# Broadcasting the per-token inverse norms (FFN and memory) across partitions with TensorE transposes in place of diagonal-matrix products

A Trainium2 kernel in raw Bass, reviewed for correctness before it was run.

## The reference

~~~python
import jax, jax.numpy as jnp
from jax import lax
import numpy as np
D_MODEL = 1024
BATCH = 1
SEQ = 256
DEPTH = 2
ATT_HEADS = 4
D_ATT = D_MODEL // 2
ATT_DV = D_ATT // ATT_HEADS
ATT_DK = ATT_DV // 2
CC_CH = D_MODEL // 4
CC_GROUPS = 4
CC_K = 31
SC_CH = D_MODEL // 4
SC_K = 3
D_MIX = D_ATT + CC_CH + SC_CH
Q_COLS = ATT_HEADS * 2 * ATT_DK
K_COLS = ATT_HEADS * 2 * ATT_DK
V_COLS = ATT_HEADS * ATT_DV
CC_COLS = 2 * CC_CH
SC_COLS = 3 * SC_CH
D_IN = Q_COLS + K_COLS + V_COLS + CC_COLS + SC_COLS
D_FF = ((8 * D_MODEL // 3 + 255) // 256) * 256
MEM_LEN = 256
XA_HEADS = 4
XA_HD = D_MODEL // XA_HEADS
Q_BLOCK = 128
EPS = 1e-6
kernel_name = "hymba_style_diffattn_conformer_shortconv_hybrid"
def rms_norm(x, g):
    xf = x.astype(jnp.float32)
    y = xf * lax.rsqrt(jnp.mean(xf * xf, axis=-1, keepdims=True) + EPS)
    return (y * g.astype(jnp.float32)).astype(x.dtype)
def layer_norm(x, g, b):
    xf = x.astype(jnp.float32)
    mu = jnp.mean(xf, axis=-1, keepdims=True)
    var = jnp.mean(jnp.square(xf - mu), axis=-1, keepdims=True)
    y = (xf - mu) * lax.rsqrt(var + EPS)
    return (y * g.astype(jnp.float32) + b.astype(jnp.float32)).astype(x.dtype)
def swiglu(h, w_gate, w_up, w_down):
    return (jax.nn.silu(h @ w_gate) * (h @ w_up)) @ w_down
def causal_depthwise_conv(u, w):
    k_w, c = w.shape
    return lax.conv_general_dilated(
        u, w[:, None, :].astype(u.dtype), window_strides=(1,), padding=[(k_w - 1, 0)],
        dimension_numbers=("NWC", "WIO", "NWC"), feature_group_count=c)
def diff_attention(q, k, v, lam, slopes):
    b, t = q.shape[0], q.shape[1]
    n_blocks = t // Q_BLOCK
    kpos = jnp.arange(t)
    scale = ATT_DK ** -0.5
    def block(i):
        start = i * Q_BLOCK
        qb = lax.dynamic_slice_in_dim(q, start, Q_BLOCK, axis=1)
        s = jnp.einsum("bqhcd,bkhcd->bhcqk", qb, k).astype(jnp.float32) * scale
        dist = (start + jnp.arange(Q_BLOCK))[:, None] - kpos[None, :]
        bias = -slopes[:, None, None] * dist.astype(jnp.float32)[None]
        s = jnp.where((dist >= 0)[None, None, None], s + bias[None, :, None], -jnp.inf)
        p = jax.nn.softmax(s, axis=-1)
        a = p[:, :, 0] - lam * p[:, :, 1]
        return jnp.einsum("bhqk,bkhd->bqhd", a.astype(v.dtype), v)
    out = lax.map(block, jnp.arange(n_blocks))
    return jnp.moveaxis(out, 0, 1).reshape(b, t, ATT_HEADS, ATT_DV)
def setup_inputs(seed: int = 0) -> dict:
    key = jax.random.key(seed)
    ks = iter(jax.random.split(key, 40))
    def nrm(shape, scale):
        return jax.random.normal(next(ks), shape, jnp.float32) * scale
    def gain(shape):
        return 1.0 + nrm(shape, 0.02)
    L, D, F = DEPTH, D_MODEL, D_FF
    return {
        "x": nrm((BATCH, SEQ, D), 1.0),
        "mem": nrm((BATCH, MEM_LEN, D), 1.0),
        "ffn1_norm": gain((L, D)),
        "ffn1_w_gate": nrm((L, D, F), D ** -0.5),
        "ffn1_w_up": nrm((L, D, F), D ** -0.5),
        "ffn1_w_down": nrm((L, F, D), F ** -0.5),
        "mix_norm": gain((L, D)),
        "w_in": nrm((L, D, D_IN), D ** -0.5),
        "lam_q1": nrm((L, ATT_DK), 0.1),
        "lam_k1": nrm((L, ATT_DK), 0.1),
        "lam_q2": nrm((L, ATT_DK), 0.1),
        "lam_k2": nrm((L, ATT_DK), 0.1),
        "diff_subln": gain((L, ATT_DV)),
        "cc_dw": nrm((L, CC_K, CC_CH), CC_K ** -0.5),
        "cc_dw_b": nrm((L, CC_CH), 0.01),
        "cc_ln_g": gain((L, CC_CH)),
        "cc_ln_b": nrm((L, CC_CH), 0.01),
        "sc_dw": nrm((L, SC_K, SC_CH), SC_K ** -0.5),
        "w_out": nrm((L, D_MIX, D), D_MIX ** -0.5),
        "xa_norm": gain((L, D)),
        "mem_norm": gain((L, D)),
        "xa_wq": nrm((L, D, XA_HEADS * XA_HD), D ** -0.5),
        "xa_wkv": nrm((L, D, 2 * XA_HEADS * XA_HD), D ** -0.5),
        "xa_wo": nrm((L, XA_HEADS * XA_HD, D), D ** -0.5),
        "ffn2_norm": gain((L, D)),
        "ffn2_w_gate": nrm((L, D, F), D ** -0.5),
        "ffn2_w_up": nrm((L, D, F), D ** -0.5),
        "ffn2_w_down": nrm((L, F, D), F ** -0.5),
        "final_norm": gain((D,)),
    }
def reference(x, mem, ffn1_norm, ffn1_w_gate, ffn1_w_up, ffn1_w_down, mix_norm, w_in,
              lam_q1, lam_k1, lam_q2, lam_k2, diff_subln, cc_dw, cc_dw_b, cc_ln_g, cc_ln_b,
              sc_dw, w_out, xa_norm, mem_norm, xa_wq, xa_wkv, xa_wo, ffn2_norm, ffn2_w_gate,
              ffn2_w_up, ffn2_w_down, final_norm):
    b, t, _ = x.shape
    slopes = 2.0 ** (-8.0 * jnp.arange(1, ATT_HEADS + 1, dtype=jnp.float32) / ATT_HEADS)
    for l in range(DEPTH):
        x = x + 0.5 * swiglu(rms_norm(x, ffn1_norm[l]), ffn1_w_gate[l], ffn1_w_up[l], ffn1_w_down[l])
        z = rms_norm(x, mix_norm[l]) @ w_in[l]
        zq, zk, zv, zc, zs = jnp.split(
            z, np.cumsum([Q_COLS, K_COLS, V_COLS, CC_COLS])[:].tolist(), axis=-1)
        lam_init = 0.8 - 0.6 * float(np.exp(-0.3 * l))
        lam = (jnp.exp(jnp.sum(lam_q1[l].astype(jnp.float32) * lam_k1[l].astype(jnp.float32)))
               - jnp.exp(jnp.sum(lam_q2[l].astype(jnp.float32) * lam_k2[l].astype(jnp.float32)))
               + lam_init)
        q = zq.reshape(b, t, ATT_HEADS, 2, ATT_DK)
        k = zk.reshape(b, t, ATT_HEADS, 2, ATT_DK)
        v = zv.reshape(b, t, ATT_HEADS, ATT_DV)
        o_att = diff_attention(q, k, v, lam, slopes)
        o_att = (rms_norm(o_att, diff_subln[l]) * (1.0 - lam_init)).reshape(b, t, D_ATT)
        ca, cg = jnp.split(zc, 2, axis=-1)
        u = ca * jax.nn.sigmoid(cg)
        u = causal_depthwise_conv(u, cc_dw[l]) + cc_dw_b[l]
        o_cc = jax.nn.silu(layer_norm(u, cc_ln_g[l], cc_ln_b[l]))
        gb, gc, hs = jnp.split(zs, 3, axis=-1)
        o_sc = gb * causal_depthwise_conv(gc * hs, sc_dw[l])
        x = x + jnp.concatenate([o_att, o_cc, o_sc], axis=-1) @ w_out[l]
        hq = (rms_norm(x, xa_norm[l]) @ xa_wq[l]).reshape(b, t, XA_HEADS, XA_HD)
        kv = rms_norm(mem, mem_norm[l]) @ xa_wkv[l]
        mk, mv = jnp.split(kv.reshape(b, MEM_LEN, 2, XA_HEADS, XA_HD), 2, axis=2)
        mk, mv = mk[:, :, 0], mv[:, :, 0]
        s = jnp.einsum("bqhd,bmhd->bhqm", hq, mk).astype(jnp.float32) * (XA_HD ** -0.5)
        p = jax.nn.softmax(s, axis=-1).astype(mv.dtype)
        o = jnp.einsum("bhqm,bmhd->bqhd", p, mv).reshape(b, t, XA_HEADS * XA_HD)
        x = x + o @ xa_wo[l]
        x = x + 0.5 * swiglu(rms_norm(x, ffn2_norm[l]), ffn2_w_gate[l], ffn2_w_up[l], ffn2_w_down[l])
    return rms_norm(x, final_norm)
_drawn_inputs = setup_inputs
def setup_inputs(seed=0):
    import zlib
    import numpy as np
    out = dict(_drawn_inputs(seed))
    spreads = {}
    factors = {'ffn1_norm': 3.739,
     'lam_q1': 3.103,
     'lam_k2': 2.801,
     'diff_subln': 4.854,
     'cc_dw_b': 7.347,
     'cc_ln_g': 6.607,
     'cc_ln_b': 8.0,
     'xa_norm': 8.0,
     'mem_norm': 8.0,
     'ffn2_norm': 6.05,
     'final_norm': 2.745}
    for name, (base, spread) in spreads.items():
        noise = np.random.default_rng([zlib.crc32(name.encode()), seed]).standard_normal(out[name].shape)
        drawn = base * np.exp(spread * noise) if base else spread * noise
        out[name] = __import__('jax').numpy.asarray(drawn.astype(out[name].dtype))
    for name, factor in factors.items():
        out[name] = (out[name] * factor).astype(out[name].dtype)
    return out
~~~

## The kernel before

This version passed the check below.

Parts that the change does not touch are left out, as marked.

~~~python
from contextlib import ExitStack
import concourse.bass as bass
from concourse import mybir
F32 = mybir.dt.float32
F32R = mybir.dt.float32r
BF16 = mybir.dt.bfloat16
ALU = mybir.AluOpType
ACT = mybir.ActivationFunctionType
AX_X = mybir.AxisListType.X
P = 128
EPS = 1e-6
NORMS = ("ffn1_norm", "mix_norm", "xa_norm", "ffn2_norm", "mem_norm")
D, T, L, F = 1024, 256, 2, 2816
HEADS, DK, DV = 4, 64, 128
CC, KC, KS = 256, 31, 3
XH, XD = 4, 256
KD = D // P
TT = T // P
N = 512
CF = P
STEPS = F // CF
LAST = STEPS - 1
BLOCK = 2048
RING = 3 * BLOCK
LOADS = 16
SLOTS_H = 4
OUT_ORDER = (3, 2, 0, 1)
AHEAD = 0
PIECES = ((0, 4),)
FFN_BLOCKS = 3 * STEPS
MIDDLE = 11 + 8 + 4 + 4 + 4
NB = 2 * FFN_BLOCKS + MIDDLE
NIN, NKV, NOUT, NQ, NO = 13, 8, 4, 6, 4
X_PARTS = ((0, 1), (1, 2), (2, 4), (4, 6), (6, 8))
# ... lines 35 to 63 left out
RING_BLOCKS = [((l,) + name, width) for l in range(L) for name, width in layer_blocks(l)]
INDEX = {name: i for i, (name, width) in enumerate(RING_BLOCKS)}
# ... lines 66 to 74 left out
PLACE, BEFORE = ring_places()
TRANSFERS = [2 if (name[1] == "q" and name[2] >= 4) or (name[1] == "in" and name[2] in (7, 8)) or (
# ... lines 77 to 79 left out
A_PAIR = (1, 0, 2, 3)
A_CC, A_SC, A_ATT = 0, 2, 4
C_GAIN = 0
C_SUB = C_GAIN + 8 * len(NORMS)
C_CCW = C_SUB + 1
C_CCB = C_CCW + 2 * KC
C_LNG = C_CCB + 2
C_LNB = C_LNG + 2
C_SCW = C_LNB + 2
C_LAM = C_SCW + 2 * KS
C_INIT = C_LAM + 4 * DK
C_REST = C_INIT + 1
NPAR = C_REST + 1
K_ID = 0
K_MEAN = K_ID + P
K_DIST = K_MEAN + P
NCONST = K_DIST + TT * T
MASKED = 1e30
# ... lines 98 to 107 left out
def hymba_kernel(nc, x_d, mem_d, memT_d, w_d, par_d, const_d, fin_d, out_d):
    ctx = ExitStack()
    with ctx:
        def sb(name, shape, dt=F32):
            return ctx.enter_context(nc.sbuf_tensor(name, shape, dt))
        def sem(name):
            return ctx.enter_context(nc.semaphore(name))
        def overlay(first, second):
            with nc.sbuf_tensor(*first) as early:
                pass
            return early, ctx.enter_context(nc.sbuf_tensor(*second))
# ... lines 119 to 127 left out
        m_hi, m_lo = m[:, :, 0, :], m[:, :, 1, :]
        hT_hi = sb("hT_hi", [P, SLOTS_H, T], F32R)
        hT_lo = sb("hT_lo", [P, SLOTS_H, T], F32R)
        const = sb("const", [P, NCONST])
        ident = const[:, K_ID:K_ID + P]
        mean_w = const[:, K_MEAN:K_MEAN + P]
        par = sb("par", [P, NPAR])
        half = sb("half", [P, 8])
# ... lines 136 to 141 left out
        var = sb("var", [P, TT])
        rinv = sb("rinv", [P, TT])
        ssm = sb("ssm", [P, TT])
        rmem = sb("rmem", [P, TT])
        junk = sb("junk", [P, D], BF16)
        zqk, vx_lo = overlay(("zqk", [P, 2, TT, N], F32), ("vx_lo", [P, TT, D], F32R))
        qk_hi = sb("qk_hi", [P, 2 * HEADS, T], F32R)
        mean_r = sb("mean_r", [P, P], F32R)
        hq_hi, hq_lo = m_hi, m_lo
        p_hi, p_lo = hT_hi, hT_lo
        scratch = zqk[:, :, :, :].rearrange("p a t n -> p (a t n)")
        tail = scratch[:, 0:2 * T].rearrange("p (b t) -> p b t", b=2)
        gu = scratch[:, 2 * T:4 * T].rearrange("p (b t) -> p b t", b=2)
        sg = scratch[:, 4 * T:5 * T]
        hT = scratch[:, 5 * T:6 * T]
        diag_hi, diag_lo = hT_hi[:, SLOTS_H - 1, :], hT_lo[:, SLOTS_H - 1, :]
        rinv_bc = scratch[:, 7 * T:8 * T]
        v_sb = sb("v_sb", [P, TT, N])
        u_sb = sb("u_sb", [P, TT, CC])
        gbc = sb("gbc", [P, TT, N])
        gch = sb("gch", [P, TT, CC])
        sig = sb("sig", [P, TT, CC])
        u_pad = sb("u_pad", [P, 2, KC - 1 + T])
        s_pad = sb("s_pad", [P, 2, KS - 1 + T])
        gbT = sb("gbT", [P, 2, T])
        on_sb = sb("on_sb", [P, TT, HEADS, DV])
        acc = sb("acc", [P, 2, T])
        acc2 = sb("acc2", [P, 2, T])
# ... lines 170 to 177 left out
        sq = sig
        std = sb("std", [P, T])
        s_sb = gbc
        s_groups = (gbc[:, :, :], zqk[:, 0, :, :], zqk[:, 1, :, :])
# ... lines 182 to 205 left out
        GG = ctx.enter_context(nc.psum_tensor("G", [P, 4, N], F32))
        G = [GG[:, i, :] for i in range(4)]
        DD = ctx.enter_context(nc.psum_tensor("D", [P, 4, N], F32))
        DB = [DD[:, i, :] for i in range(4)]
# ... lines 210 to 216 left out
        s_fing = sem("final_gain_loaded")
        s_par = sem("params_loaded")
        s_mraw = sem("memT_loaded")
        s_out = sem("out_stored")
        w_in = [sem(f"w_loaded{i}") for i in range(LOADS)]
        s_hi = sem("w_hi_ready")
        s_lo = sem("w_lo_ready")
        s_blk = sem("block_multiplied")
        s_init = sem("constants_set")
        s_zero = sem("zeros_set")
        s_rmem = sem("rmem_ready")
        s_ssm = sem("ssm_ready")
        s_mdiag = sem("rmem_diag_ready")
        s_mbc = sem("rmem_in_psum")
        s_mrbc = sem("rmem_broadcast")
        s_xup = sem("x_updated")
        s_half = sem("first_half_summed")
        s_xT = sem("xT_in_psum")
        s_ahi = sem("a_hi_ready")
        s_alo = sem("a_lo_ready")
        s_ssq = sem("ssq_ready")
        s_first = sem("first_tile_squares_ready")
        s_rinv = sem("rinv_ready")
        s_diag = sem("diag_ready")
        s_bc = sem("rinv_in_psum")
        s_rbc = sem("rinv_broadcast")
        s_tail = sem("tail_copied")
        s_sum = sem("gate_up_summed")
        s_gu = sem("gate_up_scaled")
        s_silu = sem("silu_ready")
        s_h = sem("h_ready")
        s_hhi = sem("hT_hi_ready")
        s_hlo = sem("hT_lo_ready")
        s_piece = sem("last_piece_summed")
        s_end = sem("last_x_updated")
        s_sqr = sem("last_squares_ready")
# ... lines 253 to 259 left out
        conv_pe = signals("conv_pe", ["uT", "sT", "gbT", "mean", "var"])
        conv_act = signals("conv_act", ["sig", "uT", "gbc", "sT", "gbT", "sc0", "acchi", "schi", "sqhi", "std",
                                        "cchi"])
        conv_dve = signals("conv_dve", ["u", "gch", "sc", "acc", "acclo", "sq", "sclo", "sqlo", "norm", "cclo"])
# ... lines 264 to 272 left out
        SCALE = DK ** -0.5
        XSCALE = XD ** -0.5
        GROUPS = ((0, 0, 4), (1, 0, 2), (1, 2, 2))
        SLOPES = [2.0 ** (-8.0 * (h + 1) / HEADS) for h in range(HEADS)]
# ... lines 277 to 286 left out
        LAST_STAGES = ("ffn1", "out", "o", "ffn2")
        FACTORS = (0.5, 1.0, 1.0, 0.5)
        ENDS = ((0, 0, N), (0, N, D), (1, 0, N), (1, N, D))
# ... lines 290 to 297 left out
        def col(c):
            return par[:, c:c + 1]
        def tok(t):
            return slice(t * P, (t + 1) * P)
        def xT(k, q):
# ... lines 303 to 308 left out
        STORED = ((0, 0, N), (0, N, D), (1, 0, 3 * P), (1, 3 * P, D))
# ... lines 310 to 313 left out
        def load_first_x(engine, t):
            engine.dma_start(x[:, t, x_columns(0)], x_d[tok(t), x_columns(0)]).then_inc(s_x[0], 16)
        def load_x(engine, p):
            w = x_columns(p)
# ... lines 318 to 320 left out
        K_BANKS = (DD[:, 2:4, :], GG[:, 0:2, :])
        def pair(bank):
            return bank[:, :].rearrange("p (k t) -> p k t", k=2)
        HQ = (GG[:, 0:2, :], GG[:, 2:4, :], DD[:, 0:2, :], DD[:, 2:4, :])
        XA_S = G
        XA_PT = (G[2], G[3], G[0], G[1])
        XA_O = G
        S_BANKS = (DD[:, 0:2, :], GG[:, 0:2, :], GG[:, 2:4, :])
        Q_BANKS = (GG[:, 2:4, :], GG[:, 0:2, :])
        AT, PV = DB[0], DB[1]
        MEAN, VAR = G[2], G[3]
        block = ctx.enter_context(nc.Block())
        @block.sync
        def _(sp):
# ... lines 335 to 399 left out
            for i in (0, 1, 3):
                t, lo, hi = STORED[i]
                sp.wait_ge(s_fin[i], 1)
                sp.dma_start(out_d[tok(t), lo:hi], y[:, t, lo:hi]).then_inc(s_out, 16)
            sp.wait_ge(s_out, 2 * 16 * TT)
        @block.gpsimd
        def _(pool):
# ... lines 407 to 424 left out
            def norm(l, phase):
# ... lines 426 to 429 left out
                pool.drain()
                rsqrt(rinv[:, :], var[:, :], var[:, :], TT).then_inc(s_rinv, 1)
            for l in range(L):
                norm(l, 0)
                pool.drain()
                if l == 0:
                    pool.wait_ge(s_ssm, 1)
                    rsqrt(rmem[:, :], ssm[:, :], var[:, :], TT).then_inc(s_rmem, 1)
                    pool.drain()
                norm(l, 1)
# ... lines 440 to 457 left out
        def _(act):
            A = nc.scalar.activation
            def split_block(i):
                if BEFORE[i]:
                    act.wait_ge(s_blk, BEFORE[i])
                act.wait_ge(w_in[i % LOADS], landed(i))
                A(w_hi[:, part(i)], w_raw[:, part(i)], ACT.Copy).then_inc(s_hi, 1)
            def split(l, stage, n):
                split_block(INDEX[l, stage, n] if stage[:3] == "ffn" else INDEX[l, stage, 0] + n)
            def a_hi_part(q, ks):
                for k in ks:
# ... lines 469 to 471 left out
                    elif k >= 6:
                        act.wait_ge(s_alo, 8 * q + k - 1)
                    A(a_hi[:, k, :], xT(k, q), ACT.Copy, scale=gain(NORMS[q % 4], k)).then_inc(s_ahi, 1)
            def squares(q, n):
                for t in range(TT):
# ... lines 477 to 523 left out
                split(0, "ffn1", ("gu", 3, 0, 4))
            def copy_tail(l, f, c):
                act.wait_ge(s_blk, gu_end(l, f, c))
                A(tail[:, :, :], GG[:, 2 * (c % 2):2 * (c % 2) + 2, T:], ACT.Copy).then_inc(s_tail, 1)
            def silu(l, f, c):
                act.wait_ge(s_gu, chunk(l, f, c))
                A(sg[:, :], gu[:, 0, :], ACT.Silu).then_inc(s_silu, 1)
            def hidden_hi(l, f, c):
                act.wait_ge(s_h, chunk(l, f, c))
                A(hT_hi[:, c % SLOTS_H, :], hT[:, :], ACT.Copy).then_inc(s_hhi, 1)
            def broadcast(l, f):
                act.wait_ge(s_bc, 2 * l + f + 1)
                A(rinv_bc[:, :], DB[0][:, 0:T], ACT.Copy, scale=float(CC)).then_inc(s_rbc, 1)
            def memory_hi(l, k):
                act.wait_ge(s_mraw, 16 * l + 16)
                act.wait_ge(s_par, 16 * l + 16)
                A(m_hi[:, k, :], m_raw[:, k, :], ACT.Copy, scale=gain("mem_norm", k)).then_inc(s_mhi, 1)
            def memory_squares(t):
                act.drain()
                act.wait_ge(s_mem, 16)
                last = A(junk[:, :], vx[:, t, :], ACT.Square, scale=D ** -0.5, accum_out=ssm[:, t:t + 1])
                if t == TT - 1:
                    last.then_inc(s_ssm, 1)
            def ffn(l, f):
                stage = f"ffn{f + 1}"
# ... lines 549 to 581 left out
            def mixer(l):
                def q_hi(ch):
                    act.wait_ge(s_blk, INDEX[l, "in", 0] + 8 + ch)
                    A(qk_hi[:, 2 * ch:2 * ch + 2, :], Q_BANKS[ch][:, :, 0:T], ACT.Copy
                      ).then_inc(att_act.sem, att_act.one(f"q{ch}"))
                norm_start(4 * l + 1)
                split(l, "in", 4)
                split(l, "in", 5)
                act.wait_ge(s_rinv, l * 4 + 2)
                act.wait_ge(s_blk, INDEX[l, "in", 0] + 4)
                for t in range(TT):
                    last = A(sig[:, t, :], G[t][:, CC:2 * CC], ACT.Sigmoid, scale=rinv[:, t:t + 1])
                last.then_inc(conv_act.sem, conv_act.one("sig"))
                split(l, "in", 6)
                act.wait_ge(conv_pe.sem, conv_pe.at(l, "uT"))
                A(u_pad[:, :, KC - 1:], DB[0][:, :].rearrange("p (c t) -> p c t", c=2), ACT.Copy
                  ).then_inc(conv_act.sem, conv_act.one("uT"))
                if l == 0:
                    act.wait_ge(s_mbc, 1)
                    A(rmem_bc[:, :], DB[3][:, 0:T], ACT.Copy, scale=float(CC)).then_inc(s_mrbc, 1)
                split(l, "in", 7)
                act.wait_ge(s_blk, INDEX[l, "in", 0] + 6)
                for t in range(TT):
                    last = A(gbc[:, t, :], G[2 + t][:, :], ACT.Copy, scale=rinv[:, t:t + 1])
                last.then_inc(conv_act.sem, conv_act.one("gbc"))
                split(l, "in", 8)
                split(l, "in", 9)
                q_hi(0)
                act.wait_ge(conv_pe.sem, conv_pe.at(l, "sT"))
                A(s_pad[:, :, KS - 1:], DB[1][:, :].rearrange("p (c t) -> p c t", c=2), ACT.Copy
                  ).then_inc(conv_act.sem, conv_act.one("sT"))
                act.wait_ge(conv_pe.sem, conv_pe.at(l, "gbT"))
                A(gbT[:, :, :], DB[2][:, :].rearrange("p (c t) -> p c t", c=2), ACT.Copy
                  ).then_inc(conv_act.sem, conv_act.one("gbT"))
                act.drain()
                for c in range(2):
                    last = A(accs[:, c, :], s_pad[:, c, 0:T], ACT.Copy, scale=col(C_SCW + c * KS))
                last.then_inc(conv_act.sem, conv_act.one("sc0"))
                split(l, "in", 10)
# ... lines 621 to 624 left out
                for t in range(TT):
                    last = A(zqk[:, 1, t, :], G[2 + t][:, :], ACT.Copy, scale=rinv[:, t:t + 1])
                last.then_inc(att_act.sem, att_act.one("k"))
                split(l, "kv", 0)
# ... lines 629 to 638 left out
                A(elam[:, :], lam2[:, :], ACT.Exp).then_inc(att_act.sem, att_act.one("elam"))
                act.wait_ge(s_rmem, 1)
                def exp(g):
                    t, _, n = GROUPS[g]
                    W = P * (t + 1)
# ... lines 644 to 690 left out
                act.wait_ge(conv_dve.sem, conv_dve.at(l, "acc"))
                A(a_hi[:, A_ATT, :], halves_sum[:, 0, :], ACT.Copy).then_inc(conv_act.sem, conv_act.one("acchi"))
                split(l, "kv", 6)
                act.wait_ge(att_pool.sem, att_pool.at(l, "ro0"))
# ... lines 695 to 698 left out
                act.wait_ge(conv_dve.sem, conv_dve.at(l, "sc"))
                A(a_hi[:, A_SC:A_SC + 2, :], accs[:, :, :], ACT.Copy).then_inc(conv_act.sem, conv_act.one("schi"))
                act.wait_ge(conv_dve.sem, conv_dve.at(l, "sq"))
                A(a_hi[:, A_ATT + 2, :], halves_sum[:, 1, :], ACT.Copy).then_inc(conv_act.sem, conv_act.one("sqhi"))
                v_hi(2)
                aT_copy(2)
                split(l, "out", 0)
                act.wait_ge(conv_pe.sem, conv_pe.at(l, "var"))
                A(std[:, :], VAR[:, 0:T], ACT.Sqrt, bias=eps[:, 0:1]).then_inc(conv_act.sem, conv_act.one("std"))
                split(l, "out", 1)
                o_copy(1)
# ... lines 710 to 712 left out
                act.drain()
                A(a_hi[:, A_CC:A_CC + 2, :], sq[:, :, :], ACT.Copy).then_inc(conv_act.sem, conv_act.one("cchi"))
                v_hi(3)
                def o_hi(t):
                    act.wait_ge(att_pe.sem, att_pe.at(l, f"oT{t}"))
                    A(a_hi[:, A_ATT:, tok(t)], G[2 + t][:, :].rearrange("p (h t) -> p h t", h=HEADS), ACT.Copy,
                      scale=gsub[:, 0:1]).then_inc(att_act.sem, att_act.one(f"oT{t}"))
                split(l, "out", 2)
                o_hi(0)
# ... lines 722 to 727 left out
            def cross(l):
# ... lines 729 to 731 left out
                def hq_hi_part(h):
                    if h == 0:
                        act.wait_ge(xa_pe.sem, xa_pe.at(l, "q0"))
                    else:
                        act.wait_ge(s_blk, INDEX[l, "q", 0] + 3 + h)
                    A(hq_hi[:, 2 * h:2 * h + 2, :], HQ[h][:, :, 0:T], ACT.Copy).then_inc(xa_act.sem, xa_act.one(f"hq{h}"))
                def exp(h):
                    act.wait_ge(xa_dve.sem, xa_dve.at(l, f"max{h}"))
# ... lines 740 to 747 left out
                def oT_hi(h):
                    act.wait_ge(xa_pe.sem, xa_pe.at(l, f"pv{h}"))
                    A(a_hi[:, 2 * h:2 * h + 2, :], pair(XA_O[h]), ACT.Copy).then_inc(xa_act.sem, xa_act.one(f"oT{h}"))
                hq_hi_part(0)
                hq_hi_part(1)
# ... lines 753 to 786 left out
            def scaled(i):
                t, lo, hi = STORED[i]
                act.wait_ge(s_recip, t + 1)
                act.wait_ge(s_gained, t + 1)
                A(y[:, t, lo:hi], y[:, t, lo:hi], ACT.Copy, scale=rinv[:, t:t + 1]).then_inc(s_fin[i], 1)
            for p, (t, lo, hi) in enumerate(ENDS):
                act.drain()
# ... lines 794 to 804 left out
            t, lo, hi = STORED[2]
            act.dma_start(out_d[tok(t), lo:hi], y[:, t, lo:hi]).then_inc(s_out, 16)
        @block.vector
        def _(dve):
            V = nc.vector
# ... lines 810 to 815 left out
            def a_lo_part(q, ks):
                for k in ks:
                    dve.wait_ge(s_ahi, 8 * q + k + 1)
                    V.scalar_tensor_tensor(a_lo[:, k, :], xT(k, q), gain(NORMS[q % 4], k),
                                           a_hi[:, k, :].bitcast(F32), ALU.mult, ALU.subtract).then_inc(s_alo, 1)
            def x_update(n, factor):
                for t in range(TT):
# ... lines 823 to 835 left out
            def first_norm():
# ... lines 837 to 863 left out
                a_lo_part(0, range(*parts[4]))
                part_of(5, 0)
                a_lo_part(0, range(*parts[5]))
                part_of(4, 1)
                first_tile_squares(1)
                dve.wait_ge(s_mean, 16)
                V.tensor_copy(mean_r[:, :], mean_w)
                part_of(5, 1)
                split(0, "ffn1", ("gu", 2, 0, 2))
                split(0, "ffn1", ("gu", 2, 2, 4))
                pair_sum(0, 0, 0)
                dve.wait_ge(s_id, 1)
                rinv_diag(0, 0)
                split(0, "ffn1", ("gu", 2, 4, 8))
                pair_scale(0, 0, 0)
                hidden(0, 0, 0)
                split(0, "ffn1", ("down", 0))
                hidden_lo(0, 0, 0)
                split(0, "ffn1", ("gu", 3, 0, 4))
            def rinv_diag(l, f):
                dve.wait_ge(s_rinv, 4 * l + 3 * f + 1)
                for t in range(TT):
                    V.tensor_scalar(diag_hi[:, tok(t)], ident, rinv[:, t:t + 1], None, ALU.mult)
                dve.drain()
                for t in range(TT):
                    last = V.scalar_tensor_tensor(diag_lo[:, tok(t)], ident, rinv[:, t:t + 1], diag_hi[:, tok(t)].bitcast(F32),
                                                  ALU.mult, ALU.subtract)
                last.then_inc(s_diag, 1)
            def pair_sum(l, f, c):
                dve.wait_ge(s_tail, chunk(l, f, c))
                V.tensor_tensor(gu[:, :, :], GG[:, 2 * (c % 2):2 * (c % 2) + 2, 0:T], tail[:, :, :], ALU.add
                                ).then_inc(s_sum, 1)
            def pair_scale(l, f, c):
                if c == 0:
                    dve.wait_ge(s_rbc, 2 * l + f + 1)
                dve.drain()
                V.tensor_tensor(gu[:, :, :], gu[:, :, :],
                                rinv_bc[:, :].rearrange("p (b t) -> p b t", b=1).to_broadcast([P, 2, T]), ALU.mult
                                ).then_inc(s_gu, 1)
            def hidden(l, f, c):
                dve.wait_ge(s_silu, chunk(l, f, c))
                V.tensor_tensor(hT[:, :], gu[:, 1, :], sg[:, :], ALU.mult).then_inc(s_h, 1)
            def hidden_lo(l, f, c):
                dve.wait_ge(s_hhi, chunk(l, f, c))
                V.tensor_tensor(hT_lo[:, c % SLOTS_H, :], hT[:, :], hT_hi[:, c % SLOTS_H, :].bitcast(F32),
                                ALU.subtract).then_inc(s_hlo, 1)
            def memory_lo(l, k):
                dve.wait_ge(s_mhi, KD * l + k + 1)
                V.scalar_tensor_tensor(m_lo[:, k, :], m_raw[:, k, :], gain("mem_norm", k),
                                       m_hi[:, k, :].bitcast(F32), ALU.mult, ALU.subtract).then_inc(s_mlo, 1)
            def ffn(l, f):
                stage = f"ffn{f + 1}"
                if (l, f) == (0, 0):
                    first_norm()
                else:
                    norm_lo(4 * l + 3 * f)
                    rinv_diag(l, f)
                    split(l, stage, ("gu", 2, 0, 8))
                    split(l, stage, ("down", 0))
                    pair_sum(l, f, 0)
                    pair_scale(l, f, 0)
                    hidden(l, f, 0)
                    hidden_lo(l, f, 0)
                for c in range(1, STEPS):
                    pair_sum(l, f, c)
                    pair_scale(l, f, c)
                    if c + 2 < STEPS:
                        split(l, stage, ("gu", c + 2) + late_parts(l, f, c + 2)[-1])
                    if c == STEPS - 2:
# ... lines 933 to 948 left out
                    split_block(after_ffn(l, f)[3])
            def mixer(l):
                norm_lo(4 * l + 1)
                split(l, "in", 4)
                dve.wait_ge(s_par, 16 * l + 16)
                for i in range(2):
                    q, k = C_LAM + 2 * i * DK, C_LAM + (2 * i + 1) * DK
                    last = V.scalar_tensor_tensor(lamj[:, i, :], par[:, q:q + DK], 1.0, par[:, k:k + DK],
                                                  ALU.mult, ALU.mult, accum_out=lam2[:, i:i + 1])
                last.then_inc(att_dve.sem, att_dve.one("lam2"))
                V.tensor_scalar(gsub[:, :], col(C_SUB), col(C_REST), -1.0, ALU.mult, ALU.mult)
                split(l, "in", 5)
                if l == 0:
                    dve.wait_ge(s_rmem, 1)
                    for t in range(TT):
                        last = V.tensor_scalar(std[:, tok(t)], ident, rmem[:, t:t + 1], None, ALU.mult)
                    last.then_inc(s_mdiag, 1)
                dve.wait_ge(s_rinv, l * 4 + 2)
                dve.wait_ge(conv_act.sem, conv_act.at(l, "sig"))
                for t in range(TT):
                    last = V.scalar_tensor_tensor(u_sb[:, t, :], G[t][:, 0:CC], rinv[:, t:t + 1], sig[:, t, :],
                                                  ALU.mult, ALU.mult)
                last.then_inc(conv_dve.sem, conv_dve.one("u"))
                split(l, "in", 6)
                def taps(ks):
                    for n, j in enumerate(ks):
                        to = (acc, acc2)[j % 2]
                        for c in range(2):
                            w = col(C_CCW + c * KC + j)
# ... lines 978 to 980 left out
                            elif j == 1:
                                V.tensor_scalar(to[:, c, :], src, w, None, ALU.mult)
                            else:
                                V.scalar_tensor_tensor(to[:, c, :], src, w, to[:, c, :], ALU.mult, ALU.add)
# ... lines 985 to 1047 left out
                def scores(g):
                    t, h0, n = GROUPS[g]
                    W = P * (t + 1)
# ... lines 1051 to 1066 left out
                def combine(g):
                    t, h0, n = GROUPS[g]
                    W = P * (t + 1)
# ... lines 1070 to 1114 left out
                V.tensor_tensor(a_lo[:, A_ATT, :], halves_sum[:, 0, :], a_hi[:, A_ATT, :].bitcast(F32),
                                ALU.subtract).then_inc(conv_dve.sem, conv_dve.one("acclo"))
                kx_lo_part(3)
                split(l, "kv", 6)
# ... lines 1119 to 1127 left out
                V.tensor_tensor(a_lo[:, A_SC:A_SC + 2, :], accs[:, :, :], a_hi[:, A_SC:A_SC + 2, :].bitcast(F32),
                                ALU.subtract).then_inc(conv_dve.sem, conv_dve.one("sclo"))
                dve.wait_ge(conv_act.sem, conv_act.at(l, "sqhi"))
                V.tensor_tensor(a_lo[:, A_ATT + 2, :], halves_sum[:, 1, :], a_hi[:, A_ATT + 2, :].bitcast(F32),
                                ALU.subtract).then_inc(conv_dve.sem, conv_dve.one("sqlo"))
                split(l, "kv", 7)
                vx_lo_part(2)
                split(l, "out", 0)
                dve.wait_ge(conv_act.sem, conv_act.at(l, "std"))
                V.reciprocal(std[:, :], std[:, :])
                dve.drain()
# ... lines 1139 to 1163 left out
            def cross(l):
# ... lines 1165 to 1194 left out
                def oT_lo(h):
                    dve.wait_ge(xa_act.sem, xa_act.at(l, f"oT{h}"))
                    k = slice(2 * h, 2 * h + 2)
                    V.tensor_tensor(a_lo[:, k, :], pair(XA_O[h]), a_hi[:, k, :].bitcast(F32), ALU.subtract
                                    ).then_inc(xa_dve.sem, xa_dve.one(f"oT{h}"))
                dve.wait_ge(s_rinv, 4 * l + 3)
                V.tensor_scalar(xs[:, :], rinv[:, :], XSCALE, None, ALU.mult)
                hq_lo_part(0)
                hq_lo_part(1)
                if l == 0:
                    dve.wait_ge(s_mrbc, 1)
                row_max(0)
                split(l, "o", 0)
# ... lines 1208 to 1249 left out
            def scaled(i):
                t, lo, hi = STORED[i]
                V.tensor_scalar(y[:, t, lo:hi], y[:, t, lo:hi], rinv[:, t:t + 1], None, ALU.mult).then_inc(s_fin[i], 1)
            def inverse(t):
                dve.wait_ge(s_root, t + 1)
                V.reciprocal(rinv[:, t:t + 1], froot[:, t:t + 1]).then_inc(s_recip, 1)
                dve.drain()
            dve.wait_ge(s_fing, 16)
# ... lines 1258 to 1260 left out
            dve.wait_ge(s_sqr, 1)
            V.tensor_scalar(fbias[:, 0:1], ssf[:, 0:1], EPS, None, ALU.add).then_inc(s_bias, 1)
            update(1)
            dve.drain()
# ... lines 1265 to 1269 left out
            dve.wait_ge(s_sqr, 3)
            V.tensor_scalar(fbias[:, 1:2], ssf[:, 2:3], EPS, None, ALU.add).then_inc(s_bias, 1)
            dve.drain()
            gained(1, 1)
# ... lines 1274 to 1277 left out
        def _(pe):
            M = nc.tensor.matmul
            TR = nc.tensor.transpose
# ... lines 1281 to 1283 left out
            def product(out, hi, lo, whi, wlo, start, stop):
                M(out, hi, whi, start=start, stop=False)
                M(out, hi, wlo, start=False, stop=False)
                return M(out, lo, whi, start=False, stop=stop)
            def wide(l, stage, i, ahi, alo, banks, ks, cols=N, ready=None, between=None):
                whi, wlo = weights(INDEX[l, stage, i])
                for n, k in enumerate(ks):
# ... lines 1291 to 1299 left out
            def first_down(l, stage, i, hi, lo, ks, between):
# ... lines 1301 to 1309 left out
                last.then_inc(s_blk, 1)
            def down(l, stage, i, hi, lo, ks, start, between=None):
                whi, wlo = weights(INDEX[l, stage, i])
                for n, k in enumerate(ks):
# ... lines 1314 to 1349 left out
            def first_blocks(l, q):
                for i in range(4):
                    if i == 1:
                        second_transposes(q)
                    wide(l, "in", i, a_hi, a_lo, G[0:2], range(2 * i, 2 * i + 2), ready=8 * q)
            def head_columns(src, whi, wlo, tiles, banks, ks, width, ready=None, between=None, low_first=False):
                def high_weights():
                    for k in ks:
# ... lines 1358 to 1390 left out
            def queries(l, h, between):
                whi, wlo = weights(INDEX[l, "q", 2 + h])
                head_columns(a, whi, wlo, (0, 1), (DB[0:2], DB[2:4])[h - 2], range(KD), T, between=between).then_inc(s_blk, 1)
            def gate_up(l, f, c, ks, ready=None, low_first=False):
                for (bl, stage, n), _ in RING_BLOCKS:
                    if (bl, stage) == (l, f"ffn{f + 1}") and n[0:2] == ("gu", c) and n[2] <= ks[0] < n[3]:
# ... lines 1397 to 1437 left out
            def transpose_pairs(src, banks, signals_, names):
                for b, bank in enumerate(banks):
                    for i in range(2):
                        for t in range(TT):
                            last = TR(bank[:, i * T + t * P:i * T + (t + 1) * P], src(t, 2 * b + i), ident)
                    if names[b]:
                        last.then_inc(signals_.sem, signals_.one(names[b]))
            def warm(n):
                for _ in range(n):
                    M(DB[3][:, 0:P], acc[:, 0, 0:P], acc[:, 0, 0:P], start=True, stop=True)
            def ffn(l, f):
                stage, q = f"ffn{f + 1}", 4 * l + 3 * f
                if q == 0:
# ... lines 1451 to 1459 left out
                    x_transposes(q, range(6, 8))
                    gate_up(l, f, 0, range(4, 6), ready=0)
                    gate_up(l, f, 0, range(6, 8), ready=0)
                    gate_up(l, f, 1, range(4, 6), low_first=True)
                    gate_up(l, f, 1, range(6, 8))
                else:
                    for k in range(0, KD, 2):
                        if k == 2:
                            second_transposes(q)
                        gate_up(l, f, 0, range(k, k + 2), ready=8 * q)
                        gate_up(l, f, 1, range(k, k + 2), low_first=True)
                def rinv_broadcast():
                    pe.wait_ge(s_diag, 2 * l + f + 1)
                    M(DB[0][:, 0:T], mean_r[:, :], diag_hi, start=True, stop=False)
                    M(DB[0][:, 0:T], mean_r[:, :], diag_lo, start=False, stop=True).then_inc(s_bc, 1)
                if q:
                    rinv_broadcast()
                def hidden_ready(c):
                    pe.wait_ge(s_hlo, chunk(l, f, c))
                def down_chunk(c):
                    hidden_ready(c)
                    down(l, stage, ("down", c), hT_hi, hT_lo, (c % SLOTS_H,), c == 0)
                for c in range(2, STEPS):
                    pe.wait_ge(s_sum, chunk(l, f, c - 2))
                    for ks in late_parts(l, f, c):
                        gate_up(l, f, c, range(*ks))
                        if (q, c, ks) == (0, 2, (0, 2)):
# ... lines 1487 to 1491 left out
                hidden_ready(LAST)
                ks = ((STEPS - 2) % SLOTS_H, LAST % SLOTS_H)
                if q < 4 * L - 1:
                    last_down(q, hT_hi, hT_lo, ks)
                    return
                whi, wlo = weights(last_of(l, stage))
                for t, at, end in ENDS:
                    c = at // N
                    for n, k in enumerate(ks):
                        w = slice(n * D + at, n * D + end)
                        last = product(DB[2 * c + t][:, at - c * N:end - c * N], hT_hi[:, k, tok(t)], hT_lo[:, k, tok(t)],
                                       whi[:, w], wlo[:, w], False, n == 1)
                    last.then_inc(s_piece, 1)
            def mixer(l):
                first_blocks(l, 4 * l + 1)
                wide(l, "in", 4, a_hi, a_lo, G[2:4], range(4))
                pe.wait_ge(conv_dve.sem, conv_dve.at(l, "u"))
                transpose_pairs(lambda t, i: u_sb[:, t, i * P:(i + 1) * P], [DB[0]], conv_pe, ["uT"])
                if l == 0:
                    pe.wait_ge(s_mdiag, 1)
                    for t in range(TT):
                        last = M(DB[3][:, tok(t)], mean_w, std[:, tok(t)], start=True, stop=True)
                    last.then_inc(s_mbc, 1)
                wide(l, "in", 5, a_hi, a_lo, G[2:4], range(4, 8))
                wide(l, "in", 6, a_hi, a_lo, G[0:2], range(8), cols=CC)
                pe.wait_ge(conv_act.sem, conv_act.at(l, "gbc"))
                def self_queries(ch):
                    whi, wlo = weights(INDEX[l, "in", 7 + ch])
                    head_columns(a, whi, wlo, (0, 1), (G[2:4], G[0:2])[ch], range(KD), T).then_inc(s_blk, 1)
                self_queries(0)
                pe.wait_ge(conv_dve.sem, conv_dve.at(l, "gch"))
                transpose_pairs(lambda t, i: gch[:, t, i * P:(i + 1) * P], [DB[1]], conv_pe, ["sT"])
                transpose_pairs(lambda t, i: gbc[:, t, i * P:(i + 1) * P], [DB[2]], conv_pe, ["gbT"])
                self_queries(1)
                pe.wait_ge(att_dve.sem, att_dve.at(l, "qlo0"))
# ... lines 1527 to 1531 left out
                pe.wait_ge(att_act.sem, att_act.at(l, "k"))
                transpose_pairs(lambda t, i: zqk[:, 1, t, i * P:(i + 1) * P], [DB[1], DB[2]], att_pe, ["kT0", "kT1"])
                wide(l, "in", 12, a_hi, a_lo, G[0:2], range(4, 8))
                PRODUCTS = ((qk_hi, qk_hi), (qk_hi, qk_lo), (qk_lo, qk_hi))
                def S(g):
                    t, h0, n = GROUPS[g]
                    W = P * (t + 1)
# ... lines 1539 to 1573 left out
                BETWEEN = {5: lambda: moment("mean", A_ATT, MEAN), 6: lambda: moment("var", A_ATT + 2, VAR)}
                def kv(i):
# ... lines 1576 to 1579 left out
                    if (l, i) == (0, 0):
                        pe.wait_ge(s_mrbc, 1)
                    if i < 4:
                        whi, wlo = weights(INDEX[l, "kv", i])
# ... lines 1584 to 1601 left out
                kv(7)
                def out(i, between=None):
                    k = 2 * A_PAIR[i]
                    down(l, "out", i, a_hi, a_lo, (k, k + 1), False, between=between)
# ... lines 1606 to 1624 left out
            def cross(l):
# ... lines 1626 to 1645 left out
                def pv(h):
# ... lines 1647 to 1655 left out
                    last.then_inc(xa_pe.sem, xa_pe.one(f"pv{h}"))
                def o(h, between=None):
                    pe.wait_ge(xa_dve.sem, xa_dve.at(l, f"oT{h}"))
                    down(l, "o", h, a_hi, a_lo, (2 * h, 2 * h + 1), h == 0, between=between)
# ... lines 1660 to 1683 left out
def kernel(**inputs):
# ... lines 1685 to 1764 left out
    args = [nc.dram_tensor(k, v.shape, F32, kind="ExternalInput").ap() for k, v in arrays.items()]
    out = nc.dram_tensor("out_dram", (T, D), F32, kind="ExternalOutput").ap()
# ... lines 1767 to 1770 left out
~~~

## The change

The FFN stages and the memory keys need a per-token factor laid along the free dimension and repeated on all partitions. Until now VectorE built a diagonal from `rinv` or `rmem`, and TensorE multiplied it by the 1/256 mean matrix, with ScalarE restoring the factor of 256. The new form transposes the column itself, read with `to_broadcast([P, P])`, straight into PSUM. This takes the diagonal builds off VectorE, drops two semaphores and two rescales, and lets TensorE start as soon as Pool has the inverse root.

~~~diff
--- before.py
+++ after.py
@@ -153,9 +153,8 @@
         tail = scratch[:, 0:2 * T].rearrange("p (b t) -> p b t", b=2)
         gu = scratch[:, 2 * T:4 * T].rearrange("p (b t) -> p b t", b=2)
         sg = scratch[:, 4 * T:5 * T]
         hT = scratch[:, 5 * T:6 * T]
-        diag_hi, diag_lo = hT_hi[:, SLOTS_H - 1, :], hT_lo[:, SLOTS_H - 1, :]
         rinv_bc = scratch[:, 7 * T:8 * T]
         v_sb = sb("v_sb", [P, TT, N])
         u_sb = sb("u_sb", [P, TT, CC])
         gbc = sb("gbc", [P, TT, N])
@@ -225,9 +224,8 @@
         s_init = sem("constants_set")
         s_zero = sem("zeros_set")
         s_rmem = sem("rmem_ready")
         s_ssm = sem("ssm_ready")
-        s_mdiag = sem("rmem_diag_ready")
         s_mbc = sem("rmem_in_psum")
         s_mrbc = sem("rmem_broadcast")
         s_xup = sem("x_updated")
         s_half = sem("first_half_summed")
@@ -236,9 +234,8 @@
         s_alo = sem("a_lo_ready")
         s_ssq = sem("ssq_ready")
         s_first = sem("first_tile_squares_ready")
         s_rinv = sem("rinv_ready")
-        s_diag = sem("diag_ready")
         s_bc = sem("rinv_in_psum")
         s_rbc = sem("rinv_broadcast")
         s_tail = sem("tail_copied")
         s_sum = sem("gate_up_summed")
@@ -532,9 +529,9 @@
                 act.wait_ge(s_h, chunk(l, f, c))
                 A(hT_hi[:, c % SLOTS_H, :], hT[:, :], ACT.Copy).then_inc(s_hhi, 1)
             def broadcast(l, f):
                 act.wait_ge(s_bc, 2 * l + f + 1)
-                A(rinv_bc[:, :], DB[0][:, 0:T], ACT.Copy, scale=float(CC)).then_inc(s_rbc, 1)
+                A(rinv_bc[:, :], DB[0][:, 0:T], ACT.Copy).then_inc(s_rbc, 1)
             def memory_hi(l, k):
                 act.wait_ge(s_mraw, 16 * l + 16)
                 act.wait_ge(s_par, 16 * l + 16)
                 A(m_hi[:, k, :], m_raw[:, k, :], ACT.Copy, scale=gain("mem_norm", k)).then_inc(s_mhi, 1)
@@ -597,9 +594,9 @@
                 A(u_pad[:, :, KC - 1:], DB[0][:, :].rearrange("p (c t) -> p c t", c=2), ACT.Copy
                   ).then_inc(conv_act.sem, conv_act.one("uT"))
                 if l == 0:
                     act.wait_ge(s_mbc, 1)
-                    A(rmem_bc[:, :], DB[3][:, 0:T], ACT.Copy, scale=float(CC)).then_inc(s_mrbc, 1)
+                    A(rmem_bc[:, :], DB[3][:, 0:T], ACT.Copy).then_inc(s_mrbc, 1)
                 split(l, "in", 7)
                 act.wait_ge(s_blk, INDEX[l, "in", 0] + 6)
                 for t in range(TT):
                     last = A(gbc[:, t, :], G[2 + t][:, :], ACT.Copy, scale=rinv[:, t:t + 1])
@@ -872,24 +869,14 @@
                 split(0, "ffn1", ("gu", 2, 0, 2))
                 split(0, "ffn1", ("gu", 2, 2, 4))
                 pair_sum(0, 0, 0)
                 dve.wait_ge(s_id, 1)
-                rinv_diag(0, 0)
                 split(0, "ffn1", ("gu", 2, 4, 8))
                 pair_scale(0, 0, 0)
                 hidden(0, 0, 0)
                 split(0, "ffn1", ("down", 0))
                 hidden_lo(0, 0, 0)
                 split(0, "ffn1", ("gu", 3, 0, 4))
-            def rinv_diag(l, f):
-                dve.wait_ge(s_rinv, 4 * l + 3 * f + 1)
-                for t in range(TT):
-                    V.tensor_scalar(diag_hi[:, tok(t)], ident, rinv[:, t:t + 1], None, ALU.mult)
-                dve.drain()
-                for t in range(TT):
-                    last = V.scalar_tensor_tensor(diag_lo[:, tok(t)], ident, rinv[:, t:t + 1], diag_hi[:, tok(t)].bitcast(F32),
-                                                  ALU.mult, ALU.subtract)
-                last.then_inc(s_diag, 1)
             def pair_sum(l, f, c):
                 dve.wait_ge(s_tail, chunk(l, f, c))
                 V.tensor_tensor(gu[:, :, :], GG[:, 2 * (c % 2):2 * (c % 2) + 2, 0:T], tail[:, :, :], ALU.add
                                 ).then_inc(s_sum, 1)
@@ -916,9 +903,8 @@
                 if (l, f) == (0, 0):
                     first_norm()
                 else:
                     norm_lo(4 * l + 3 * f)
-                    rinv_diag(l, f)
                     split(l, stage, ("gu", 2, 0, 8))
                     split(l, stage, ("down", 0))
                     pair_sum(l, f, 0)
                     pair_scale(l, f, 0)
@@ -957,13 +943,8 @@
                                                   ALU.mult, ALU.mult, accum_out=lam2[:, i:i + 1])
                 last.then_inc(att_dve.sem, att_dve.one("lam2"))
                 V.tensor_scalar(gsub[:, :], col(C_SUB), col(C_REST), -1.0, ALU.mult, ALU.mult)
                 split(l, "in", 5)
-                if l == 0:
-                    dve.wait_ge(s_rmem, 1)
-                    for t in range(TT):
-                        last = V.tensor_scalar(std[:, tok(t)], ident, rmem[:, t:t + 1], None, ALU.mult)
-                    last.then_inc(s_mdiag, 1)
                 dve.wait_ge(s_rinv, l * 4 + 2)
                 dve.wait_ge(conv_act.sem, conv_act.at(l, "sig"))
                 for t in range(TT):
                     last = V.scalar_tensor_tensor(u_sb[:, t, :], G[t][:, 0:CC], rinv[:, t:t + 1], sig[:, t, :],
@@ -1468,11 +1449,12 @@
                             second_transposes(q)
                         gate_up(l, f, 0, range(k, k + 2), ready=8 * q)
                         gate_up(l, f, 1, range(k, k + 2), low_first=True)
                 def rinv_broadcast():
-                    pe.wait_ge(s_diag, 2 * l + f + 1)
-                    M(DB[0][:, 0:T], mean_r[:, :], diag_hi, start=True, stop=False)
-                    M(DB[0][:, 0:T], mean_r[:, :], diag_lo, start=False, stop=True).then_inc(s_bc, 1)
+                    pe.wait_ge(s_rinv, 4 * l + 3 * f + 1)
+                    for t in range(TT):
+                        last = TR(DB[0][:, tok(t)], rinv[:, t:t + 1].to_broadcast([P, P]), ident)
+                    last.then_inc(s_bc, 1)
                 if q:
                     rinv_broadcast()
                 def hidden_ready(c):
                     pe.wait_ge(s_hlo, chunk(l, f, c))
@@ -1507,11 +1489,11 @@
                 wide(l, "in", 4, a_hi, a_lo, G[2:4], range(4))
                 pe.wait_ge(conv_dve.sem, conv_dve.at(l, "u"))
                 transpose_pairs(lambda t, i: u_sb[:, t, i * P:(i + 1) * P], [DB[0]], conv_pe, ["uT"])
                 if l == 0:
-                    pe.wait_ge(s_mdiag, 1)
+                    pe.wait_ge(s_rmem, 1)
                     for t in range(TT):
-                        last = M(DB[3][:, tok(t)], mean_w, std[:, tok(t)], start=True, stop=True)
+                        last = TR(DB[3][:, tok(t)], rmem[:, t:t + 1].to_broadcast([P, P]), ident)
                     last.then_inc(s_mbc, 1)
                 wide(l, "in", 5, a_hi, a_lo, G[2:4], range(4, 8))
                 wide(l, "in", 6, a_hi, a_lo, G[0:2], range(8), cols=CC)
                 pe.wait_ge(conv_act.sem, conv_act.at(l, "gbc"))
~~~

## The check

The check is the build for the chip, then a run in the instruction-level simulator with its race detector on. The run must end, and the outputs must be finite and agree with the reference within bounds. The ways it can end:

A. it passes
B. a data race: two accesses to the same memory (SBUF, PSUM or DRAM) that nothing orders, a PSUM bank conflict among them
C. a semaphore race: a wait that different increments can meet, or an increment or clear that is not ordered with a wait and can change what the wait sees
D. deadlock or hang: instructions wait on each other for ever, whether the build finds the cycle, the simulator stops, or the run times out
E. NaN or inf turns up in an output or on the way
F. wrong values: finite, but they differ from the reference by more than the check allows
G. a read of memory that was never written or still holds another tile's data, or an access out of bounds
H. the build refuses the kernel: no space, an operand or instruction that the hardware rules do not allow, or a check of the builder such as low-precision accumulation
I. the chip stops the program with an error

## The review, before the run

**Arithmetic.** The operand `rinv[:, t:t + 1].to_broadcast([P, P])` holds `rinv[p, t]` at every column j. Its transpose holds `rinv[p, t]` at row j, column p, which is token `t*128 + p` on every partition. The two transposes fill `DB[0][:, 0:256]`, exactly what `broadcast` copies.

The old product carried 1/256 from the mean matrix, so dropping `scale=float(CC)` is right in both copies. Operand, identity and output are all F32, as in `transpose_pairs`, so the hi/lo split is not needed.

**Counts.** Pool raises `s_rinv` once per norm, four per layer. For q = 4l + 3f the wait is q + 1, the value `rinv_diag` used. `s_bc` still rises once per FFN, on the second transpose, against `2 * l + f + 1`. `s_mbc` rises once. Every new PE wait was already implied by the old chain, so no new wait cycle arises.

**DB[0] reuse.** The `s_diag` wait used to put the PE write after all of VectorE's `norm_lo`; this lost edge matters most.
- If xT sits in the D banks, its readers are `a_hi_part` and `a_lo_part`. For q > 0, `rinv_broadcast()` follows the `gate_up(..., ready=8 * q)` calls over k = 0..7. Those consume `a_hi` and `a_lo` up to count 8q + 8, so both readers are finished.
- For q = 0 the call comes after the k = 6, 7 blocks and `pe.wait_ge(s_sum, chunk(l, f, c - 2))`, and VectorE's `pair_sum` follows all its a_lo work.
- The first `down` into DB[0] waits on `s_hlo`, which follows `pair_scale`, `s_rbc` and ScalarE's read.

**DB[3] in layer 0.** `s_rmem` is an early signal and orders little. However, PE has already passed `conv_dve.at(l, "u")`, and VectorE reached "u" after the removed diagonal code, so the old `s_mdiag` edge was redundant. The next writer, `kv(0)`, still waits on `s_mrbc`.

**rinv, now read by PE.** Pool's next write follows `s_ssq`. ScalarE produces those squares after it has waited on `s_bc`, and after an x update that needs PE's last down product. In the tail, `inverse(t)` on VectorE follows PE's last pieces. Neither can overtake the transpose.

**rmem.** It is written once. VectorE lost its direct `s_rmem` wait, but the next line waits `s_rinv >= 2`. Pool raises that after the `rmem` root and a drain. ScalarE keeps its own `s_rmem` wait.

**rinv_bc.** ScalarE overwrites scratch that earlier held zqk, vx_lo or the previous FFN's factor. Old PE reads precede `s_bc` in PE order. Old VectorE reads precede the a_lo counts that PE waited on.

**Removed drain and storage.** `pair_scale` keeps its own `dve.drain()`, so the sum-to-scale hazard does not depend on the one in `rinv_diag`. Slot 3 of hT and `std` merely lose an early use. `mean_r` was first read in the broadcast; any later mixer read follows VectorE signals raised well after its copy.

**ident on PE.** The visible `s_id` wait is VectorE's. The x transposes earlier in PE's stream already need the identity, so PE must have its own ordering there.

**Least trusted place.** This is the zero-step operand in `TR`. Elsewhere in the visible code `to_broadcast` feeds only VectorE. The Trainium skill (TensorE page, weight-path modes) gives a fast-load column step range of -1,023 to 1,024, which includes 0, and excludes fp32 from that path. The SBUF page requires that dim 0 step one row, and it does here. The pattern is [[row, 128], [0, 128]], aligned to 4 bytes. No rule shown forbids it.

Chances: A 0.89, B 0.03, C 0.01, D 0.01, E 0.01, F 0.02, G 0.01, H 0.02, I 0.00.

Forecast: A

## The result

The version passed the check. It also gave the right result on a Trainium2 chip.

## Which parts matter

Each of these was run through the same check:

- the change without its part at lines 536 to 601 (from `A(rinv_bc[:, :], DB[0][:, 0:T], ACT.Copy, scale=float(CC)).then_inc(s_`) of the kernel before: gave wrong values ("output 0 (1, 256, 1024): relative error 1.253e+00 (under 2e-2 is asked for); farthest at (0, 57, 436): 11.933287620544434 for -4.344071388244629")

## Why

**Scale.** The old path multiplied a diagonal by `mean_r` or `mean_w` and restored the size with `scale=float(CC)`, where CC is 256. A transpose against `ident` only moves values, so the factor must go from both copies, `A(rinv_bc[:, :], DB[0][:, 0:T], ACT.Copy)` and `A(rmem_bc[:, :], DB[3][:, 0:T], ACT.Copy)`.

The run without that part decides this. With the new transposes and the old factor the check reports wrong values, relative error 1.253e+00 against a limit of 2e-2. Both copies lie in the part that was left out, so the run does not show how much each one contributes. In the FFN, `pair_scale` multiplies gate and up alike by `rinv_bc`, so both would be 256 times too large, one of them inside the SiLU.

**Layout.** `rinv[:, t:t + 1].to_broadcast([P, P])` repeats one column along the free dimension. Its transpose has token p of tile t in column p on every partition, and `DB[0][:, tok(t)]` puts the two tiles side by side. That is the layout `pair_scale` takes from `rinv_bc`. Pairing `tok(t)` with the other tile's column of `rinv` would have given tokens the other tile's factors (not run).

**When PE may read rinv.** `pe.wait_ge(s_rinv, 4 * l + 3 * f + 1)` uses the count that the removed `rinv_diag` used. For (l, f) = (0, 0), (0, 1), (1, 0), (1, 1) it is 1, 4, 5 and 8, matching four increments per layer in `norm`. A wait one lower would let PE read `rinv` before the current norm is written (not run).

**When ScalarE may read the bank.** `last.then_inc(s_bc, 1)` sits after the loop, on the second transpose, so the semaphore rises once per FFN. ScalarE waits for `2 * l + f + 1`, which is 1 to 4. An increment inside the loop would double the counts and release ScalarE before the second tile is in PSUM (not run).

**Reuse of DB[0].** For q > 0, PE has passed `gate_up(l, f, 0, range(k, k + 2), ready=8 * q)` for every k before it calls `rinv_broadcast()`. The later `down` takes `c == 0` as its start flag and follows `hidden_ready(c)`, which waits on `s_hlo`. On VectorE, `hidden_lo` comes after `pair_scale`, and that waits on `s_rbc`, so ScalarE's copy is over. Both transposes share a bank, but neither accumulates, so clearing the bank's written-bits does no harm.

**Layer 0 memory factor.** `pe.wait_ge(s_rmem, 1)` is weaker than the old `s_mdiag` wait. PE has, however, just waited on `conv_dve.at(l, "u")`, which VectorE raised after the removed diagonal code, so nothing is lost. PE still waits on `s_mrbc` before the first `kv` block.

**Next write of rinv.** PE is now a reader of `rinv`, which Pool writes again at the next norm and VectorE writes in `inverse(t)` at the end. The chain runs through `s_bc`, ScalarE's copy, the FFN and the later squares. The Pool waits in `norm` are among the lines left out, so the printed code does not show this chain whole. The race detector reported nothing, which supports the chain without naming the link that closes it.

**What is not settled.** No run moves a wait or an increment, so the ordering arguments rest on the code and the clean pass. No run shows whether the change saves time.

## On a chip

A simulator pass alone would leave open whether TensorE on the chip reads an fp32 transpose operand with a step of 0 as the simulator does; the chip run gave the right result, which settles this for the shape used here. A right result from a chip run does not prove every ordering, since a missing order can stay hidden when the accesses happen not to overlap in time.

## The review in hindsight

The forecast was right. The step that decided it is the arithmetic: "The old product carried 1/256 from the mean matrix, so dropping `scale=float(CC)` is right in both copies." The run with the factor kept confirms that the two edits belong together. The place it trusted least, the zero-step operand in `TR`, caused no trouble in the build, the simulator or on the chip; the dim 0 rule supports it, while the step range belongs to the fast-load path, which fp32 does not take, so that range settles nothing for this operand.

One weakness is real but small. The paragraph on `rinv` says "Neither can overtake the transpose" without quoting the waits that carry the chain. The clean pass agrees with that claim, but it does not show which link holds.

## What to carry to other kernels

When a product with a scaled constant matrix is replaced by a transpose, find every later rescale that undid the constant and change it in the same step; here the old factor on the new path gave a relative error of 1.253. When an intermediate buffer and its semaphore are removed, list the edges that the old wait carried besides its own data and show for each what still provides it. Note also the new reader: the source buffer's next writer must now be ordered after the engine that reads it directly.
